# A change to a kernel

A Trainium2 kernel in raw Bass. Each change is traced through the code before it is run; then its result is given, and at the end why.

## The inputs

From the reference program:

~~~python
D_MODEL = 2048
BATCH = 1
SEQ = 256
DEPTH = 2
CHUNK = 64
Q_BLOCK = 128
D_DIFF = D_MODEL // 2
DIFF_HEAD_DIM = 128
DIFF_QK_HALF = DIFF_HEAD_DIM // 2
N_DIFF_HEADS = D_DIFF // DIFF_HEAD_DIM
DIFF_SCALE = 1.0 / math.sqrt(DIFF_QK_HALF)
D_POOL = D_MODEL // 4
POOL_WINDOWS = (2, 4, 8, 16)
N_POOL_GROUPS = len(POOL_WINDOWS)
POOL_GROUP = D_POOL // N_POOL_GROUPS
CONV_CH = D_MODEL // 4
CONV_K = 31
D_IN = 3 * D_DIFF + D_POOL + 2 * CONV_CH
D_MIX = D_DIFF + D_POOL + CONV_CH
D_FF = ((8 * D_MODEL // 3 + 127) // 128) * 128
FFN_CONV_K = 3
RMS_EPS = 1e-6
LN_EPS = 1e-5
kernel_name = "hybrid_diffattn_pool_conformer_convffn"
_drawn_inputs = setup_inputs
def setup_inputs(seed: int = 0) -> dict:
    key = jax.random.key(seed)
    ks = jax.random.split(key, 24)
    f32 = jnp.float32
    nrm = lambda k, shape, scale: jax.random.normal(k, shape, f32) * scale
    L = DEPTH
    return {
        "x": jax.random.normal(ks[0], (BATCH, SEQ, D_MODEL), f32),
        "norm_mix": 1.0 + nrm(ks[1], (L, D_MODEL), 0.05),
        "w_in": nrm(ks[2], (L, D_MODEL, D_IN), D_MODEL ** -0.5),
        "lam_q1": nrm(ks[3], (L, DIFF_QK_HALF), 0.1),
        "lam_k1": nrm(ks[4], (L, DIFF_QK_HALF), 0.1),
        "lam_q2": nrm(ks[5], (L, DIFF_QK_HALF), 0.1),
        "lam_k2": nrm(ks[6], (L, DIFF_QK_HALF), 0.1),
        "diff_head_gain": 1.0 + nrm(ks[7], (L, N_DIFF_HEADS, DIFF_HEAD_DIM), 0.05),
        "pool_w": nrm(ks[8], (L, N_POOL_GROUPS, POOL_GROUP, POOL_GROUP), POOL_GROUP ** -0.5),
        "pool_scale": 1.0 + nrm(ks[9], (L, D_POOL), 0.1),
        "conv_dw_w": nrm(ks[10], (L, CONV_K, CONV_CH), CONV_K ** -0.5),
        "conv_dw_b": nrm(ks[11], (L, CONV_CH), 0.02),
        "conv_ln_g": 1.0 + nrm(ks[12], (L, CONV_CH), 0.05),
        "conv_ln_b": nrm(ks[13], (L, CONV_CH), 0.02),
        "conv_pw_w": nrm(ks[14], (L, CONV_CH, CONV_CH), CONV_CH ** -0.5),
        "conv_pw_b": nrm(ks[15], (L, CONV_CH), 0.02),
        "w_out": nrm(ks[16], (L, D_MIX, D_MODEL), D_MIX ** -0.5),
        "norm_ffn": 1.0 + nrm(ks[17], (L, D_MODEL), 0.05),
        "w_ffn_in": nrm(ks[18], (L, D_MODEL, 2 * D_FF), D_MODEL ** -0.5),
        "ffn_conv_w": nrm(ks[19], (L, FFN_CONV_K, D_FF), FFN_CONV_K ** -0.5),
        "ffn_conv_b": nrm(ks[20], (L, D_FF), 0.02),
        "w_ffn_out": nrm(ks[21], (L, D_FF, D_MODEL), D_FF ** -0.5),
        "final_norm": 1.0 + nrm(ks[22], (D_MODEL,), 0.05),
    }
def setup_inputs(seed=0):
    import zlib
    import numpy as np
    out = dict(_drawn_inputs(seed))
    spreads = {}
    factors = {'conv_dw_b': 3.396, 'conv_ln_b': 7.193, 'conv_pw_b': 4.502, 'ffn_conv_b': 4.652}
    for name, (base, spread) in spreads.items():
        noise = np.random.default_rng([zlib.crc32(name.encode()), seed]).standard_normal(out[name].shape)
        drawn = base * np.exp(spread * noise) if base else spread * noise
        out[name] = __import__('jax').numpy.asarray(drawn.astype(out[name].dtype))
    for name, factor in factors.items():
        out[name] = (out[name] * factor).astype(out[name].dtype)
    return out
~~~

## The kernel

This version passes the check below. Parts that the changes do not touch are left out, as marked.

~~~python
import math
LAYERS = 2
DM = 2048
S = 256
P = 128
KC = DM // P
NH = 8
HALF = 64
CHUNK = 64
FF = 5504
FC = FF // P
POOL_WINDOWS = (2, 4, 8, 16)
CONV_K = 31
PAD = CONV_K - 1
NT = 4
RING = 4
# ... lines 17 to 19 left out
CV, CG, V0, Q0, K0, Q1, K1, V1, PO = range(9)
A_TILES = (4, 4, 2, 4, 4, 4, 4, 2, 4)
A_BANKS = ((0, 1, 2, 3), (5, 6, 7, 0), (4, 5), (1, 2, 3, 0), (4, 5, 6, 7), (1, 2, 3, 0), (1, 2, 3, 0), (2, 3), (0, 1, 2, 3))
# ... lines 23 to 33 left out
TA = [sum(A_TILES[:g]) for g in range(9)]
# ... lines 35 to 37 left out
TD = TT + 2 * NT
TILES = TD + 16
CREDIT = 8
DONE0, SLOT0 = 1, 1
LO0 = 1
P_NF, P_NN, P_HG, P_PS, P_DW = 0, 16, 32, 40, 44
# ... lines 44 to 46 left out
P_LI = P_FF + 4 * FC
NPAR = P_LI + 2
P_LAM = NPAR
K_ND, K_ID, K_ON, K_IC = 0, 256, 384, 512
NCON = K_IC + 4 * 16
# ... lines 52 to 58 stand in the diff
WARM = 9
# ... lines 60 to 66 stand in the diff
    for j in range(CJ):
        ends += [(C0 + 16 * j + 7, TC + 8 * j + 3), (C0 + 16 * j + 15, TC + 8 * j + 7)]
# ... lines 69 to 72 left out
SLOT_INCS = PIECES - len(ENDS)
def slot_count(idx):
# ... lines 75 to 81 stand in the diff
    from concourse import mybir
    from contextlib import ExitStack
    f32, f32r = mybir.dt.float32, mybir.dt.float32r
    ALU, ACT, AX = mybir.AluOpType, mybir.ActivationFunctionType, mybir.AxisListType
    ctx = ExitStack()
    with ctx:
        def sb(name, shape, dt=f32, where=ctx):
            return where.enter_context(nc.sbuf_tensor(name, shape, dt))
# ... lines 90 to 95 stand in the diff
        gains = sb("gains", [P, DM])
# ... lines 97 to 102 stand in the diff
        con = sb("con", [P, NCON])
        par = sb("par", [P, NPAR + 1])
        credit = sb("credit", [P, 2])
# ... lines 106 to 117 stand in the diff
            kT = sb("kT", [P, NH, S], f32, mixers)
            v = sb("v", [P, 2, NH * P], f32, mixers)
            glu = sb("glu", [P, NT, PAD + S], f32, mixers)
# ... lines 121 to 144 stand in the diff
        lam_in, lam_prod = lam_all[:, 0:256], lam_all[:, 256:384]
        quarter_of = [y[:], gt[:, :, 0:S], qT[:, 0:4, :], kT[:, 0:4, :]]
        dist, ident, ones = con[:, K_ND:K_ND + S], con[:, K_ID:K_ID + P], con[:, K_ON:K_ON + P]
# ... lines 148 to 151 left out
        acc_done = sem("acc_done")
        evacuated = sem("evacuated")
# ... lines 154 to 165 left out
        zeros_ready = sem("zeros_ready")
        lam_loaded = sem("lam_loaded")
# ... lines 168 to 174 stand in the diff
        glu_ready = sem("glu_ready")
# ... lines 176 to 182 stand in the diff
        lnstd_ready = sem("lnstd_ready")
        normed = sem("normed")
        swish_ready = sem("swish_ready")
        pw_done = sem("pw_done")
        chi_ready = sem("chi_ready")
        mixc_ready = sem("mixc_ready")
        qkv_ready = sem("qkv_ready")
# ... lines 190 to 202 stand in the diff
        head_rms = sem("head_rms")
        head_scaled = sem("head_scaled")
# ... lines 205 to 233 left out
        class Steps:
# ... lines 235 to 238 left out
            def step(self, ins):
                ins.then_inc(self.sem, 1)
                self.n += 1
            def settle(self, back=0):
                self.eng.wait_ge(self.sem, self.base + self.n - back)
        block = ctx.enter_context(nc.Block())
        @block.sync
        def _(sp):
# ... lines 247 to 254 stand in the diff
                             .rearrange("o p c -> p (o c)")).then_inc(raw_landed[s], 16)
            with sp.Fori(1, LAYERS * PIECES // RING) as r:
# ... lines 257 to 260 left out
            for t in range(2):
                sp.wait_ge(front_scaled[t], 1)
                sp.dma_start(outT[:, t, 0:FRONT], xt[:, t, 0:FRONT]).then_inc(stored[t], 16)
            for t in range(2):
                sp.wait_ge(back_scaled, t + 1)
                sp.dma_start(outT[:, t, FRONT:DM], xt[:, t, FRONT:DM]).then_inc(stored[2 + t], 16)
            for q in range(4):
                sp.wait_ge(stored[q], 16)
        @block.scalar
        def _(act):
            def gain_hi(c, gains):
                nc.scalar.activation(xg[:, c, 0:S], x[:, c, :], ACT.Copy,
# ... lines 273 to 284 stand in the diff
            act.wait_ge(half_landed, 16)
            high_half(0, 0, PIECE // 2, half_hi)
# ... lines 287 to 291 left out
            act.wait_ge(x_loaded[1], 16)
# ... lines 293 to 295 left out
            for l in range(LAYERS):
# ... lines 297 to 314 left out
                def halves(tile, banks, scales=(1.0,) * NT):
                    for i, b in enumerate(banks):
                        act.wait_ge(acc_done, l * TILES + tile + i + 1 + DONE0)
                        nc.scalar.activation(half[:, i, :], ps[b][:, S:2 * S], ACT.Copy,
                                             scale=scales[i]).then_inc(half_ready, 1)
# ... lines 320 to 331 left out
                def rms(n):
                    act.wait_ge(stat_done, l * 2 + n + 1)
                    w = S + 2 if n == 0 else S
                    nc.scalar.activation(rstd[:, 0:w], ps[4][:, 0:w], ACT.Sqrt, bias=eps[:, 0:1],
                                         scale=1.0 / DM).then_inc(rms_ready, 1)
# ... lines 337 to 341 left out
                def at(idx, fn, *args):
                    hooks.setdefault(idx, []).append((fn, args))
# ... lines 344 to 348 left out
                def load_params():
                    act.wait_ge(evacuated, l * TILES + CREDIT)
# ... lines 351 to 355 left out
                def load_pointwise():
                    act.dma_start(pw_sb[:], pww[bass.ds(l, 1)].rearrange("o p c n -> p (o c) n")) \
# ... lines 358 to 361 left out
                def lam_exps():
                    act.wait_ge(params_loaded, (l + 1) * 16)
                    act.wait_ge(lam_dots, l + 1)
                    nc.scalar.activation(sm[:, 0, 0:2], mx[:, 0, 0:2], ACT.Exp).then_inc(lam_exp, 1)
# ... lines 366 to 374 stand in the diff
                def ln_std():
                    act.wait_ge(lnsq_done, l + 1)
                    nc.scalar.activation(y[:, 0, :], MISC, ACT.Sqrt, bias=eps[:, 1:2],
                                         scale=1.0 / (4 * P)).then_inc(lnstd_ready, 1)
                def swish():
                    act.wait_ge(normed, l + 1)
                    for i in range(4):
# ... lines 382 to 389 stand in the diff
                    for b in range(2):
                        for m in range(2):
# ... lines 392 to 404 stand in the diff
                        act.wait_ge(head_done, l * NH + h)
                    nc.scalar.activation(attT[:], AT[:, 0:3 * P], ACT.Copy).then_inc(attT_ready, 1)
                def evac_v(g):
                    act.wait_ge(rstd_ready, l * 2 + 1)
                    hd = 0 if g == V0 else 4 * P
                    for t in range(2):
                        act.wait_ge(acc_done, l * TILES + TA[g] + t + 1 + DONE0)
                        nc.scalar.activation(v[:, t, hd:hd + 4 * P], ps[A_BANKS[g][t]][:], ACT.Copy,
                                             scale=rstd[:, S + t:S + t + 1]).then_inc(evacuated, 1)
                def first_taps():
                    act.wait_ge(params_loaded, (l + 1) * 16)
                    act.wait_ge(glu_ready, l + 1)
                    for i in range(NT):
# ... lines 418 to 437 stand in the diff
                    nc.scalar.activation(hr[:, 4 * q:4 * q + 4, :], hs[:, 4 * q:4 * q + 4, :], ACT.Sqrt,
                                         bias=eps[:, 0:1], scale=1.0 / P).then_inc(head_rms, 1)
                def head_hi(h, region):
                    act.wait_ge(headT_done, l * NH + h + 1)
                    nc.scalar.activation(mix[:, h, 0:S], region, ACT.Copy,
                                         scale=par[:, P_HG + h:P_HG + h + 1]).then_inc(hhi_ready, 1)
                def pool_hi(*tiles):
                    for i in tiles:
                        act.wait_ge(pool_done, l * 4 + i + 1)
                        nc.scalar.activation(mix[:, 8 + i, 0:S], POOLED[i], ACT.Copy,
                                             scale=par[:, P_PS + i:P_PS + i + 1]).then_inc(phi_ready, 1)
                def copy_turned(u):
                    g, t = divmod(u, 2)
                    act.wait_ge(x_turned, u + 1)
                    nc.scalar.activation(xt[:, t, g * COLS:g * COLS + COLS], ps[6 + t][:], ACT.Copy).then_inc(x_copied, 1)
# ... lines 453 to 466 left out
                def gate_taps(j, nt):
                    act.wait_ge(gate_ready, l * FFG + j + 1)
                    for i in range(nt):
                        col = P_FF + (j * NT + i) * 4
                        nc.scalar.activation(y[:, i, :], gt[:, i, 2:S + 2], ACT.Identity,
                                             bias=par[:, bass.ds(col + 3, 1)],
                                             scale=par[:, bass.ds(col + 2, 1)]).then_inc(tap_ready, 1)
                def gate_silu(j, nt):
                    act.wait_ge(taps_done, l * FC + j * NT + nt)
                    nc.scalar.activation(y[:, 0:nt, :], y[:, 0:nt, :], ACT.Silu).then_inc(silu_ready, 1)
                def up_halves(j, tile, nt):
                    act.wait_ge(evacuated, l * TILES + tile + CREDIT)
                    halves(tile, [4 + i for i in range(nt)])
                def hidden_hi(j, nt):
                    act.wait_ge(hid_ready, l * FFG + j + 1)
                    nc.scalar.activation(hidden[:, bass.ds(j * NT, nt), 0:S], half[:, 0:nt, :],
                                         ACT.Copy).then_inc(hidhi_ready, 1)
                for idx, load in ((6, load_params), (7, load_lam), (10, load_pointwise), (12, load_poolw)):
                    at(idx, load)
                for q, (idx, late) in enumerate(((5, B0 + 11), (6, B0 + 19), (7, B0 + 27), (7, C0 + 3))):
                    at(idx, square_quarter, 0, q)
                    at(late, square_quarter, 1, q)
# ... lines 489 to 516 stand in the diff
                    if g not in (V0, V1):
# ... lines 518 to 531 left out
                else:
# ... lines 533 to 535 left out
                    for g in range(3):
# ... lines 537 to 555 stand in the diff
                run(5, C0 + 21)
                with act.Fori(1, CJ) as j:
                    own = {}
                    pair_hooks(lambda k, *f: own.setdefault(k, []).append(f), j, 0, j * 8 + TC, 8, NT)
                    for rel in range(5, 21):
                        old = C0 + rel - RING
                        count = (("tile", l * TILES + j * 8 + ENDS[old] + 1 + DONE0) if old in ENDS else
# ... lines 563 to 572 left out
            nc.scalar.activation(rt[:], rt[:], ACT.Sqrt, bias=eps[:, 0:1], scale=1.0 / DM).then_inc(token_rms, 1)
# ... lines 574 to 576 left out
        def _(dve):
            st = Steps(dve, dve_step)
            step, settle = st.step, st.settle
# ... lines 580 to 602 left out
            for l in range(LAYERS):
# ... lines 604 to 609 left out
                def add_halves(tile, banks, dst, h0, scales=None):
                    for i, b in enumerate(banks):
                        dve.wait_ge(half_ready, l * HALVES + h0 + i + 1)
                        if scales:
                            ins = nc.vector.scalar_tensor_tensor(out=dst[i], in0=ps[b][:, 0:S], scalar=scales[i],
                                                                 in1=half[:, i, :], op0=ALU.mult, op1=ALU.add)
                        else:
                            ins = nc.vector.tensor_tensor(dst[i], ps[b][:, 0:S], half[:, i, :], ALU.add)
# ... lines 618 to 637 left out
                def fold_quarters(n):
# ... lines 639 to 641 left out
                    nc.vector.tensor_tensor(ssq[:], y[:, 0, :], y[:, 1, :], ALU.add).then_inc(ssq_ready, 1)
                def make_glu():
                    dve.wait_ge(gated, l + 1)
                    settle()
                    nc.vector.tensor_tensor(glu[:, :, PAD:], glu[:, :, PAD:], half[:], ALU.mult).then_inc(glu_ready, 1)
                taps = [(k, i) for k in range(1, CONV_K) for i in range(NT)]
                def conv(a, b):
                    for n in range(a, b):
                        k, i = taps[n]
                        w = par[:, P_DW + i * CONV_K + k:P_DW + i * CONV_K + k + 1]
                        if k == 1:
                            dve.wait_ge(first_tap, l * NT + i + 1)
                        else:
                            settle(NT - 1 - (i if k == CONV_K - 1 else 0))
                        ins = nc.vector.scalar_tensor_tensor(out=gt[:, i, 0:S], in0=glu[:, i, k:k + S], scalar=w,
                                                             in1=gt[:, i, 0:S], op0=ALU.mult, op1=ALU.add)
                        if k == CONV_K - 1:
                            ins.then_inc(conv_done, 1)
# ... lines 660 to 668 stand in the diff
                    settle()
                    nc.vector.tensor_tensor(gt[:, :, 0:S], gt[:, :, 0:S], y[:, 1:2, :].to_broadcast([P, NT, S]),
# ... lines 671 to 677 stand in the diff
                    t, h = (qT, kT)[g in (K0, K1)], (0 if g in (Q0, K0) else 4)
                    add_halves(TA[g], A_BANKS[g], [t[:, h + i, :] for i in range(NT)], H0[g],
                               HEAD_SCALE[g] if g in HEAD_SCALE else None)
# ... lines 681 to 686 stand in the diff
                    dve.wait_ge(scores_done, l * NH + h + 1)
                    nc.vector.memset(held[:], 0.0)
                    for b in range(2):
                        for m, bank in enumerate((S0, S1)):
                            sl = slice(b * P, P + 2 * P * b)
                            nc.vector.tensor_tensor_reduce(
                                out=E[:, h % 2, m, sl], in0=bank[:, sl], in1=dist[:, P * (1 - b):S],
                                scale=2.0 ** -(h + 1), scalar=3.0e38, op0=ALU.add, op1=ALU.min,
                                accum_out=mx[:, h, 2 * b + m:2 * b + m + 1]).then_inc(max_ready, 1)
                def inverse_sums(h):
# ... lines 697 to 714 stand in the diff
                    settle()
                    dve.wait_ge(head_copied, l * NH + 4 * q + 4)
# ... lines 717 to 723 stand in the diff
                                                   scalar=par[:, P_HG + h:P_HG + h + 1], in1=mix[:, h, 0:S],
                                                   op0=ALU.mult, op1=ALU.subtract).then_inc(mixh_ready, 1)
                def evac_pool():
                    add_halves(TA[PO], A_BANKS[PO], [glu[:, i, PAD:] for i in range(NT)], H0[PO])
                    nc.vector.tensor_tensor(glu[:, :, PAD:], glu[:, :, PAD:], rbc(NT), ALU.mult).then_inc(pool_in, 1)
# ... lines 729 to 733 left out
                def windows():
                    step(nc.vector.tensor_tensor(sums2[:, :, 1:W], glu[:, 0:2, 1:W], glu[:, 0:2, 0:W - 1], ALU.add))
                    settle()
# ... lines 737 to 805 left out
                def gate_taps(j, nt):
                    for k in (1, 0):
                        for i in range(nt):
# ... lines 809 to 813 left out
                            ins = nc.vector.scalar_tensor_tensor(out=y[:, i, :], in0=gt[:, i, k:k + S],
# ... lines 815 to 828 left out
                def hidden_lo(j, nt):
                    dve.wait_ge(hidhi_ready, l * FFG + j + 1)
                    nc.vector.tensor_tensor(hidden[:, bass.ds(j * NT, nt), S:2 * S], half[:, 0:nt, :],
                                            hidden[:, bass.ds(j * NT, nt), 0:S], ALU.subtract).then_inc(hidden_ready, 1)
# ... lines 833 to 836 left out
                def at(idx, fn, *args):
                    hooks.setdefault(idx, []).append((fn, args))
# ... lines 839 to 848 left out
                at(11, inverse_rms, 0)
# ... lines 850 to 869 stand in the diff
                    at(8 * g + 9, evac_qk, g)
# ... lines 871 to 878 left out
                at(76, scale_heads, 1)
# ... lines 880 to 970 left out
        def _(pe):
# ... lines 972 to 974 left out
            for l in range(LAYERS):
# ... lines 976 to 982 left out
                def at(idx, fn, *args):
                    hooks.setdefault(idx, []).append((fn, args))
                def arrived(idx, j=None):
                    pe.wait_ge(lo_ready, l * PIECES + idx + 1 + LO0)
                def group(piece0, tile, free, banks, nk, moving, ready=None, rel0=None, hook=True):
# ... lines 988 to 995 left out
                    for batch in batches:
# ... lines 997 to 1002 left out
                        for n in range(0, len(order), 2):
# ... lines 1004 to 1017 left out
                            for m, (p, blk, k, i) in enumerate(pair):
                                last = low_product(banks[i], (rel0 + p) % RING, blk, moving(k), k == nk - 1)
# ... lines 1020 to 1027 left out
                def v_group(piece0, tile, free, banks):
                    for p in range(8):
# ... lines 1030 to 1034 left out
                        for n, (kk, t) in enumerate(order):
# ... lines 1036 to 1044 left out
                            last = nc.tensor.matmul(bank, xl, wh, start=False, stop=k == KC - 1)
                            if k == KC - 1:
                                last.then_inc(acc_done, 1)
                            elif n == 3:
                                last.then_inc(slot_free, 1)
                        for fn, args in hooks.get(piece0 + p, ()):
                            fn(*args)
                def mm(out, lhsT, rhs, first=True, last=True):
                    return nc.tensor.matmul(out, lhsT, rhs, start=first, stop=last)
                def stats(n):
                    pe.wait_ge(consts_loaded, 16)
                    pe.wait_ge(ssq_ready, l * 2 + n + 1)
                    pe.wait_ge(evacuated, l * TILES + (TC if n else 0) + CREDIT)
                    last = mm(ps[4][:, 0:S], ones, ssq[:])
                    if n == 0:
                        mm(ps[4][:, S:S + 1], ssq[:, 0:P], ones[:, 0:1])
                        last = mm(ps[4][:, S + 1:S + 2], ssq[:, P:S], ones[:, 0:1])
                    last.then_inc(stat_done, 1)
                def ln_sum():
                    pe.wait_ge(presummed, l * 2 + 1)
                    mm(MISC, ones, sq[:, 0, :]).then_inc(lnsum_done, 1)
# ... lines 1066 to 1079 stand in the diff
                    if h == 0:
                        pe.wait_ge(rstd_ready, l * 2 + 1)
                    else:
                        pe.wait_ge(max_ready, 4 * (l * NH + h))
                    for b in range(2):
                        for m, bank in enumerate((S0, S1)):
                            rows = slice(HALF * m, HALF * m + HALF)
                            last = mm(bank[:, b * P:P + 2 * P * b], qT[rows, h, b * P:b * P + P],
                                      kT[rows, h, 0:P * (b + 1)])
                    last.then_inc(scores_done, 1)
                def transpose_att(h):
                    pe.wait_ge(att_ready, l * 16 + 2 * h + 2)
# ... lines 1092 to 1098 stand in the diff
                    if h in (0, 4):
                        pe.wait_ge(evacuated, l * TILES + TA[V0 if h == 0 else V1] + 2 + CREDIT)
                    hd = slice(h * P, h * P + P)
                    mm(OUT[:, 0:P], attT[:, 0:P], v[:, 0, hd])
                    mm(OUT[:, P:S], attT[:, P:2 * P], v[:, 0, hd], True, False)
                    mm(OUT[:, P:S], attT[:, 2 * P:3 * P], v[:, 1, hd], False, True).then_inc(head_done, 1)
                def transpose_head(h, region):
                    pe.wait_ge(head_scaled, l * 16 + 2 * h + 2)
                    if h < 2:
                        pe.wait_ge(max_ready, 4 * (l * NH + NH))
                    elif h < 4:
                        pe.wait_ge(mixh_ready, l * NH + h - 1)
                    else:
                        pe.wait_ge(mixp_ready, l * 4 + h - 3)
                    for b in range(2):
                        last = nc.tensor.transpose(region[:, b * P:b * P + P], qT[:, h, b * P:b * P + P], ident)
                    last.then_inc(headT_done, 1)
                def pool_products(*tiles):
                    pe.wait_ge(poolw_landed, (l + 1) * 16)
                    for i in tiles:
                        pe.wait_ge(pooled_ready, l * 6 + (3 if i < 2 else 6))
                        if i == 0:
                            pe.wait_ge(mixh_ready, l * NH + 4)
                        elif i == 2:
                            pe.wait_ge(mixc_ready, l * 4 + 4)
                        elif i == 3:
                            pe.wait_ge(head_sq, l * 16 + 16)
                        mm(POOLED[i], poolw_sb[:, i, :], half[:, i, :]).then_inc(pool_done, 1)
# ... lines 1127 to 1143 stand in the diff
                    return xg[:, k, :]
# ... lines 1145 to 1147 left out
                for g in range(9):
                    free = [last_tile[b] for b in A_BANKS[g]]
                    if g == V0:
                        pe.wait_ge(rms_ready, l * 2 + 1)
                    if g in (V0, V1):
                        v_group(8 * g, TA[g], free, A_BANKS[g])
                    else:
                        group(8 * g, TA[g], free, A_BANKS[g], KC, x_moving, x_from(0) if g == 0 else None)
                    for i, b in enumerate(A_BANKS[g]):
# ... lines 1157 to 1182 left out
                def turn_x(u):
# ... lines 1184 to 1188 left out
                    for i in range(NT):
                        last = nc.tensor.transpose(ps[6 + t][:, i * P:i * P + P], x[:, 4 * g + i, t * P:t * P + P], ident)
# ... lines 1191 to 1240 left out
    xT = np.ascontiguousarray(a["x"][0].T.reshape(KC, P, S).transpose(1, 0, 2))
# ... lines 1242 to 1291 left out
    return dict(xT=xT, wstream=wstream, params=params, lamv=np.ascontiguousarray(lamv), consts=consts,
                poolw=poolw, pww=pww, gain_rows=np.ascontiguousarray(a["final_norm"].reshape(1, DM)))
# ... lines 1294 to 1305 left out
~~~

## The check

Each version is built for the chip and then run in the instruction-level simulator with its race detector on. The run must end, and the outputs must be finite and agree with the reference within bounds. A version can fail by a data race, a semaphore race, a deadlock, NaN or inf, wrong values, a read of memory that it has not written, or a refusal by the build. The simulator fills memory that was never written with NaN and refuses most reads of bytes that still belong to an earlier tile.

## Change 1, to the kernel above

~~~diff
--- before.py
+++ after.py
@@ -52,7 +52,7 @@
 HEAD_SCALE = {g: tuple(2.0 ** (h + i + 1) for i in range(4)) for g, h in ((Q0, 0), (Q1, 4))}
 SCORE_AT = (41, 44, 47, 50, 57, 60, 62, 65)
 VALUES_AT = (47, 50, 53, 56, 64, 66, 68, 71)
-LN_AT = 60
+LN_AT = 61
 TAPS_AT = dict(zip(range(19, 60), (4, 4, 3, 4, 4, 3, 4, 4, 3, 4, 4, 3, 4, 3, 0, 2, 4, 4, 3, 4, 4, 3, 0, 3, 3, 2, 4, 3, 1, 3,
                                    0, 0, 2, 3, 0, 4, 4, 3, 0, 4, 6)))
 assert sum(TAPS_AT.values()) == (CONV_K - 1) * NT
@@ -60,7 +60,7 @@
 COLS = NT * P
 FRONT = 3 * COLS
 FIRST_X = 4
-X_LOADS = {0: 0, 2: 1, 4: 2, 8: 3, 12: 4}
+X_PARTS = ((0, 2), (2, 2), (4, 2), (6, 2), (8, 4), (12, 4))
 def group_ends():
     ends = [(g * 8 + 7, TA[g] + A_TILES[g] - 1) for g in range(9)]
     ends += [(B0 + 8 * g + 7, TB + 4 * g + 3) for g in range(4)]
@@ -75,7 +75,7 @@
     return idx + 1 - sum(1 for e in ENDS if e <= idx)
 def lam_init(l):
     return 0.8 - 0.6 * math.exp(-0.3 * l)
-STEPS = {"dve": 226, "loop": 5, "pool": 5}
+STEPS = {"dve": 235, "loop": 5, "pool": 5}
 SEEN = {}
 def program(nc, xT, wstream, params, lamv, consts, poolw, pww, gain_rows, outT):
     import concourse.bass as bass
@@ -90,6 +90,7 @@
         def sem(name):
             return ctx.enter_context(nc.semaphore(name))
         x = sb("x", [P, KC, S])
+        sb("offset0", [P, 16])
         with ExitStack() as until_ffn_out:
             xg = sb("xg", [P, KC, 2 * S], f32r, until_ffn_out)
         xt = sb("xt", [P, 2, DM])
@@ -97,6 +98,8 @@
         ss = sb("ss", [P, 2, NT])
         rt = sb("rt", [P, 2])
         sb("rest", [P, KC * 2 * S - 3 * DM - 16])
+        ssq = sb("ssq", [P, S])
+        sb("offset1", [P, 240])
         raw = sb("raw", [P, RING, PIECE])
         whi = sb("whi", [P, RING, PIECE], f32r)
         wlo = sb("wlo", [P, RING, PIECE], f32r)
@@ -106,12 +109,14 @@
         held = sb("held", [P, 2])
         eps = sb("eps", [P, 2])
         rstd = sb("rstd", [P, S + 2])
-        ssq = sb("ssq", [P, S])
         win1 = sb("win1", [P, 2, PAD + S])
         sq = sb("sq", [P, 2, S])
         half = sb("half", [P, NT, S])
         gt = sb("gt", [P, NT, S + 2])
         y = sb("y", [P, NT, S])
+        sb("offset2", [P, 264])
+        until_last_ffn = ExitStack()
+        sb("offset3", [P, 16], f32, until_last_ffn)
         with ExitStack() as mixers:
             mix = sb("mix", [P, KC, 2 * S], f32r, mixers)
             qT = sb("qT", [P, NH, S], f32, mixers)
@@ -121,24 +126,25 @@
             pw_sb = sb("pw_sb", [P, 4, 4 * P], f32, mixers)
             poolw_sb = sb("poolw_sb", [P, 4, P], f32, mixers)
             E = sb("E", [P, 2, 2, 3 * P], f32, mixers)
-            att = sb("att", [P, 3 * P], f32, mixers)
+            att = sb("att", [P, 2, 3 * P], f32, mixers)
             attT = sb("attT", [P, 3 * P], f32, mixers)
             junk = sb("junk", [P, 2, P], f32, mixers)
             win0 = sb("win0", [P, 2, PAD + S], f32, mixers)
             mx = sb("mx", [P, NH, 4], f32, mixers)
             sm = sb("sm", [P, NH, 4], f32, mixers)
             rs = sb("rs", [P, NH, 4], f32, mixers)
+            ratio = sb("ratio", [P, NH, 2], f32, mixers)
             hs = sb("hs", [P, NH, 2], f32, mixers)
             hr = sb("hr", [P, NH, 2], f32, mixers)
-        with ExitStack() as until_last_ffn:
-            hidden0 = sb("hidden0", [P, FC, 2 * S], f32r, until_last_ffn)
-        sb("offset", [P, 496])
+        hidden0 = sb("hidden0", [P, FC, 2 * S], f32r, until_last_ffn)
+        until_last_ffn.close()
         hidden1 = sb("hidden1", [P, FC, 2 * S], f32r)
         hidden_of = (hidden0, hidden1)
         ps = [ctx.enter_context(nc.psum_tensor(f"bank{b}", [P, 512], f32)) for b in range(8)]
         S0, S1, AT = ps[4], ps[5], ps[6]
         OUT = AT[:, 0:S]
         MISC = ps[7][:, 0:S]
+        PWISE = (ps[7][:, 0:S], ps[7][:, S:2 * S])
         POOLED = [ps[4][:, 0:S], ps[5][:, 0:S], MISC, ps[6][:, 0:S]]
         HEADS = POOLED
         lam_all = E[:, 0].rearrange("p m k -> p (m k)")
@@ -168,7 +174,7 @@
         lam_dots = sem("lam_dots")
         lam_exp = sem("lam_exp")
         consts_loaded, gain_loaded = sem("consts_loaded"), sem("gain_loaded")
-        x_loaded = [sem(f"x_loaded{s}") for s in range(5)]
+        x_loaded = [sem(f"x_loaded{s}") for s in range(len(X_PARTS))]
         pointwise_landed, poolw_landed = sem("pointwise_landed"), sem("poolw_landed")
         gate_scaled = sem("gate_scaled")
         gated = sem("gated")
@@ -176,7 +182,6 @@
         conv_done = sem("conv_done")
         presummed = sem("presummed")
         lnsum_done = sem("lnsum_done")
-        mean_ready = sem("mean_ready")
         centred = sem("centred")
         squared = sem("squared")
         lnsq_done = sem("lnsq_done")
@@ -190,13 +195,10 @@
         scores_done = sem("scores_done")
         max_ready = sem("max_ready")
         exp_ready = sem("exp_ready")
-        norms_ready = sem("norms_ready")
-        first_map = sem("first_map")
         att_ready = sem("att_ready")
         attT_done = sem("attT_done")
         attT_ready = sem("attT_ready")
         head_done = sem("head_done")
-        head_inverse = sem("head_inverse")
         head_copied = sem("head_copied")
         first_tap = sem("first_tap")
         head_sq = sem("head_sq")
@@ -247,8 +249,14 @@
             sp.dma_start(par[:, P_NN:P_NN + KC], params[LAYERS][:, 0:KC]).then_inc(gain_loaded, 16)
             sp.dma_start(raw[:, 0, 0:PIECE // 2], wstream[0, :, 0:PIECE // 2]).then_inc(half_landed, 16)
             sp.dma_start(raw[:, 0, PIECE // 2:], wstream[0, :, PIECE // 2:]).then_inc(raw_landed[0], 16)
+            def load_x(part):
+                c, n = X_PARTS[part]
+                sp.dma_start(x[:, c:c + n, :], xT[:, c:c + n, :]).then_inc(x_loaded[part], 16)
             for s in range(1, RING):
+                load_x(s)
                 sp.dma_start(raw[:, s, :], wstream[s, :, :]).then_inc(raw_landed[s], 16)
+            for part in (4, 5):
+                load_x(part)
             def load(r, s):
                 sp.wait_ge(lo_ready, r * RING + (s - RING + 1) + LO0)
                 sp.dma_start(raw[:, s, :], wstream[bass.ds(r * RING + s, 1), :, :]
@@ -273,12 +281,9 @@
                                      scale=par[:, gains + c:gains + c + 1]).then_inc(xhi_ready, 1)
             def high_half(s, a, b, done):
                 nc.scalar.activation(whi[:, s, a:b], raw[:, s, a:b], ACT.Copy).then_inc(done, 1)
-            x_parts = ((0, 2), (2, 2), (4, 4), (8, 4), (12, 4))
-            for s, (c, n) in enumerate(x_parts):
-                act.dma_start(x[:, c:c + n, :], xT[:, c:c + n, :]).then_inc(x_loaded[s], 16)
-                if s == 0:
-                    act.wait_ge(evacuated, CREDIT)
-                    nc.scalar.activation(credit[:, 0:1], eps[:, 0:1], ACT.Copy)
+            act.dma_start(x[:, 0:2, :], xT[:, 0:2, :]).then_inc(x_loaded[0], 16)
+            act.wait_ge(evacuated, CREDIT)
+            nc.scalar.activation(credit[:, 0:1], eps[:, 0:1], ACT.Copy)
             act.wait_ge(gain_loaded, 16)
             act.wait_ge(x_loaded[0], 16)
             gain_hi(0, P_NN)
@@ -366,9 +371,6 @@
                 def sigmoid():
                     act.wait_ge(gate_scaled, l + 1)
                     nc.scalar.activation(half[:], half[:], ACT.Sigmoid).then_inc(gated, 1)
-                def ln_mean():
-                    act.wait_ge(lnsum_done, l + 1)
-                    nc.scalar.activation(y[:, 0, :], MISC, ACT.Copy, scale=1.0 / (4 * P)).then_inc(mean_ready, 1)
                 def ln_square():
                     act.wait_ge(centred, l + 1)
                     nc.scalar.activation(y[:], gt[:, :, 0:S], ACT.Square).then_inc(squared, 1)
@@ -382,8 +384,8 @@
                         nc.scalar.activation(gt[:, i, 0:S], gt[:, i, 0:S], ACT.Silu, bias=par[:, P_LB + i:P_LB + i + 1],
                                              scale=par[:, P_LG + i:P_LG + i + 1]).then_inc(swish_ready, 1)
                 def pw_hi(i):
-                    act.wait_ge(pw_done, l * 4 + i + 1)
-                    nc.scalar.activation(mix[:, 12 + i, 0:S], MISC, ACT.Identity,
+                    act.wait_ge(pw_done, l * 2 + i // 2 + 1)
+                    nc.scalar.activation(mix[:, 12 + i, 0:S], PWISE[i % 2], ACT.Identity,
                                          bias=par[:, P_PB + i:P_PB + i + 1]).then_inc(chi_ready, 1)
                 def exps(h):
                     act.wait_ge(max_ready, 4 * (l * NH + h + 1))
@@ -392,13 +394,6 @@
                             e = E[:, h % 2, m, b * P:P + 2 * P * b]
                             nc.scalar.activation(e, e, ACT.Exp, bias=mx[:, h, 2 * b + m:2 * b + m + 1], scale=-1.0,
                                                  accum_out=sm[:, h, 2 * b + m:2 * b + m + 1]).then_inc(exp_ready, 1)
-                def scale_first(h):
-                    act.wait_ge(norms_ready, l * NH + h + 1)
-                    if h:
-                        act.wait_ge(attT_done, l * NH + h)
-                    for b in range(2):
-                        nc.scalar.activation(att[:, b * P:P + 2 * P * b], E[:, h % 2, 0, b * P:P + 2 * P * b], ACT.Copy,
-                                             scale=rs[:, h, 2 * b:2 * b + 1]).then_inc(first_map, 1)
                 def copy_attT(h):
                     act.wait_ge(attT_done, l * NH + h + 1)
                     if h:
@@ -418,20 +413,13 @@
                         nc.scalar.activation(gt[:, i, 0:S], glu[:, i, 0:S], ACT.Identity,
                                              bias=par[:, P_DB + i:P_DB + i + 1],
                                              scale=par[:, P_DW + i * CONV_K:P_DW + i * CONV_K + 1]).then_inc(first_tap, 1)
-                def scale_heads(a, b):
-                    act.wait_ge(head_inverse, l + 1)
-                    act.wait_ge(head_copied, l * NH + 4)
-                    for h in range(a, b):
-                        for t in range(2):
-                            o = qT[:, h, t * P:t * P + P]
-                            nc.scalar.activation(o, o, ACT.Copy, scale=hr[:, h, t:t + 1]).then_inc(head_scaled, 1)
                 def head_squares(h):
                     act.wait_ge(head_done, l * NH + h + 1)
                     nc.scalar.activation(qT[:, h, :], OUT, ACT.Copy).then_inc(head_copied, 1)
                     if h:
                         act.wait_ge(head_sq, l * 16 + 2 * h)
                     for b in range(2):
-                        nc.scalar.activation(junk[:, b, :], OUT[:, b * P:b * P + P], ACT.Square,
+                        nc.scalar.activation(junk[:, b, :], OUT[:, b * P:b * P + P], ACT.Square, scale=rs[:, h, 2 * b:2 * b + 1],
                                              accum_out=hs[:, h, b:b + 1]).then_inc(head_sq, 1)
                 def heads_rms(q):
                     act.wait_ge(head_sq, l * 16 + 8 * q + 8)
@@ -489,28 +477,23 @@
                 at(11, rms, 0)
                 at(13, lam_exps)
                 at(19, first_taps)
-                for g in (V0, V1):
-                    at(8 * g + 9, evac_v, g)
-                for i in range(4):
-                    at(LN_AT + 12 + i, pw_hi, i)
+                at(8 * V0 + 9, evac_v, V0)
                 for h in range(NH):
                     n = SCORE_AT[h]
+                    at(VALUES_AT[h] + 3, head_squares, h)
                     at(n + 4, exps, h)
-                    at(n + 6, scale_first, h)
                     at(n + 8, copy_attT, h)
-                    at(VALUES_AT[h] + 3, head_squares, h)
-                at(63, heads_rms, 0)
-                at(64, scale_heads, 0, 2)
-                at(65, scale_heads, 2, 4)
                 at(VALUES_AT[7] + 4, heads_rms, 1)
                 at(18, sigmoid)
-                at(LN_AT + 3, ln_mean)
                 at(LN_AT + 4, ln_square)
-                at(LN_AT + 8, ln_std)
-                at(LN_AT + 9, swish)
+                at(70, heads_rms, 0)
+                at(70, ln_std)
+                at(70, swish)
                 for h in range(4):
-                    at(71 + 3 * (h // 2), head_hi, h, HEADS[h % 2])
+                    at(73 + 2 * (h // 2), head_hi, h, HEADS[h % 2])
                     at(79 + h // 2, head_hi, 4 + h, HEADS[h])
+                for i in range(4):
+                    at(73 + 3 * (i // 2), pw_hi, i)
                 at(77, pool_hi, 0, 1)
                 at(78, pool_hi, 2, 3)
                 for g in range(9):
@@ -537,19 +520,20 @@
                         at(D0 + DP * (g + 1) + 3, token_squares, g)
                 act.wait_ge(slot_free, l * SLOT_INCS + SLOT0)
                 hi(2, 2)
-                act.wait_ge(x_loaded[X_LOADS[4]], 16)
+                act.wait_ge(x_loaded[2], 16)
                 act.wait_ge(evacuated, l * TILES + CREDIT - 4)
                 gain_hi(4, P_NN)
                 gain_hi(5, P_NN)
                 act.wait_ge(acc_done, l * TILES + DONE0)
                 hi(3, 3)
+                act.wait_ge(x_loaded[3], 16)
                 gain_hi(6, P_NN)
                 gain_hi(7, P_NN)
-                act.wait_ge(x_loaded[X_LOADS[8]], 16)
+                act.wait_ge(x_loaded[4], 16)
                 for c in range(8, 12):
                     gain_hi(c, P_NN)
                 run(4, 5)
-                act.wait_ge(x_loaded[X_LOADS[12]], 16)
+                act.wait_ge(x_loaded[5], 16)
                 act.wait_ge(evacuated, l * TILES + CREDIT)
                 for c in range(12, KC):
                     gain_hi(c, P_NN)
@@ -660,9 +644,10 @@
                         else:
                             step(ins)
                 def ln_centre():
-                    dve.wait_ge(mean_ready, l + 1)
-                    nc.vector.tensor_tensor(gt[:, :, 0:S], gt[:, :, 0:S], y[:, 0:1, :].to_broadcast([P, NT, S]),
-                                            ALU.subtract).then_inc(centred, 1)
+                    dve.wait_ge(lnsum_done, l + 1)
+                    nc.vector.scalar_tensor_tensor(out=gt[:, :, 0:S], in0=MISC[:, None, :].to_broadcast([P, NT, S]),
+                                                   scalar=-1.0 / (4 * P), in1=gt[:, :, 0:S],
+                                                   op0=ALU.mult, op1=ALU.add).then_inc(centred, 1)
                 def ln_scale():
                     dve.wait_ge(lnstd_ready, l + 1)
                     step(nc.vector.reciprocal(y[:, 1, :], y[:, 0, :]))
@@ -671,7 +656,7 @@
                                             ALU.mult).then_inc(normed, 1)
                 def pw_lo(i):
                     dve.wait_ge(chi_ready, l * 4 + i + 1)
-                    nc.vector.scalar_tensor_tensor(out=mix[:, 12 + i, S:2 * S], in0=MISC,
+                    nc.vector.scalar_tensor_tensor(out=mix[:, 12 + i, S:2 * S], in0=PWISE[i % 2],
                                                    scalar=par[:, P_PB + i:P_PB + i + 1], in1=mix[:, 12 + i, 0:S],
                                                    op0=ALU.add, op1=ALU.subtract).then_inc(mixc_ready, 1)
                 def evac_qk(g):
@@ -681,6 +666,12 @@
                     scale = HALF ** -0.5 if t is qT else -1.0
                     nc.vector.scalar_tensor_tensor(out=t[:, h:h + 4, :], in0=t[:, h:h + 4, :], scalar=scale,
                                                    in1=rbc(NT), op0=ALU.mult, op1=ALU.mult).then_inc(qkv_ready, 1)
+                def evac_v(g):
+                    hd = 0 if g == V0 else 4 * P
+                    for t in range(2):
+                        dve.wait_ge(acc_done, l * TILES + TA[g] + t + 1 + DONE0)
+                        nc.vector.tensor_scalar(v[:, t, hd:hd + 4 * P], ps[A_BANKS[g][t]][:], rstd[:, S + t:S + t + 1], None,
+                                                ALU.mult).then_inc(evacuated, 1)
                 def maxes(h):
                     if h == 0:
                         dve.wait_ge(consts_loaded, 16)
@@ -697,18 +688,19 @@
                     dve.wait_ge(exp_ready, l * 32 + 4 * h + 4)
                     step(nc.vector.reciprocal(rs[:, h, :], sm[:, h, :]))
                     settle()
-                    r2 = rs[:, h, :].rearrange("p (b m) -> p b m", m=2)[:, :, 1]
-                    nc.vector.tensor_scalar(r2, r2, par[:, P_LAM:P_LAM + 1], None, ALU.mult).then_inc(norms_ready, 1)
+                    sums, inverses = (t[:, h, :].rearrange("p (b m) -> p b m", m=2) for t in (sm, rs))
+                    step(nc.vector.scalar_tensor_tensor(out=ratio[:, h, :], in0=sums[:, :, 0],
+                                                        scalar=par[:, P_LAM:P_LAM + 1], in1=inverses[:, :, 1],
+                                                        op0=ALU.mult, op1=ALU.mult))
                 def combine(h):
+                    settle()
+                    if h > 1:
+                        dve.wait_ge(attT_done, l * NH + h - 1)
                     for b in range(2):
-                        dve.wait_ge(first_map, l * 16 + 2 * h + b + 1)
                         sl = slice(b * P, P + 2 * P * b)
-                        nc.vector.scalar_tensor_tensor(out=att[:, sl], in0=E[:, h % 2, 1, sl],
-                                                       scalar=rs[:, h, 2 * b + 1:2 * b + 2], in1=att[:, sl],
+                        nc.vector.scalar_tensor_tensor(out=att[:, h % 2, sl], in0=E[:, h % 2, 1, sl],
+                                                       scalar=ratio[:, h, b:b + 1], in1=E[:, h % 2, 0, sl],
                                                        op0=ALU.mult, op1=ALU.add).then_inc(att_ready, 1)
-                def inverse_heads():
-                    dve.wait_ge(head_rms, l * 2 + 1)
-                    nc.vector.reciprocal(hr[:, 0:4, :], hr[:, 0:4, :]).then_inc(head_inverse, 1)
                 def scale_heads(q):
                     dve.wait_ge(head_rms, l * 2 + q + 1)
                     step(nc.vector.reciprocal(hr[:, 4 * q:4 * q + 4, :], hr[:, 4 * q:4 * q + 4, :]))
@@ -717,7 +709,8 @@
                     for h in range(4 * q, 4 * q + 4):
                         for b in range(2):
                             o = qT[:, h, b * P:b * P + P]
-                            nc.vector.tensor_scalar(o, o, hr[:, h, b:b + 1], None, ALU.mult).then_inc(head_scaled, 1)
+                            nc.vector.tensor_scalar(o, o, hr[:, h, b:b + 1], rs[:, h, 2 * b:2 * b + 1],
+                                                    ALU.mult, ALU.mult).then_inc(head_scaled, 1)
                 def head_lo(h, region):
                     dve.wait_ge(hhi_ready, l * NH + h + 1)
                     nc.vector.scalar_tensor_tensor(out=mix[:, h, S:2 * S], in0=region,
@@ -850,20 +843,21 @@
                 at(13, scale_conv_values)
                 at(12, lam_products)
                 at(14, lam_and_gains)
-                for i in range(4):
-                    at(LN_AT + 12 + i, pw_lo, i)
                 for h in range(NH):
                     n = SCORE_AT[h]
                     at(n + 3, maxes, h)
                     at(n + 5, inverse_sums, h)
                     at(n + 6, combine, h)
-                at(64, inverse_heads)
+                at(71, scale_heads, 0)
                 at(18, make_glu)
+                at(8 * V1 + 9, evac_v, V1)
                 at(LN_AT + 3, ln_centre)
-                at(LN_AT + 8, ln_scale)
+                at(70, ln_scale)
                 for h in range(4):
-                    at(71 + 3 * (h // 2), head_lo, h, HEADS[h % 2])
+                    at(73 + 2 * (h // 2), head_lo, h, HEADS[h % 2])
                     at(79 + h // 2, head_lo, 4 + h, HEADS[h])
+                for i in range(4):
+                    at(73 + 3 * (i // 2), pw_lo, i)
                 for g in (CV, CG):
                     at(8 * g + 9, evac_c, g)
                 for g in (Q0, K0, Q1, K1):
@@ -1066,14 +1060,15 @@
                 def ln_sq():
                     pe.wait_ge(presummed, l * 2 + 2)
                     mm(MISC, ones, sq[:, 0, :]).then_inc(lnsq_done, 1)
-                def pointwise(d):
-                    if d == 0:
+                def pointwise(pair):
+                    if pair == 0:
                         pe.wait_ge(pointwise_landed, (l + 1) * 16)
                         pe.wait_ge(swish_ready, l * 4 + 4)
                     else:
-                        pe.wait_ge(mixc_ready, l * 4 + d)
-                    for c in range(4):
-                        last = mm(MISC, pw_sb[:, c, d * P:d * P + P], gt[:, c, 0:S], c == 0, c == 3)
+                        pe.wait_ge(mixc_ready, l * 4 + 2)
+                    for d in (2 * pair, 2 * pair + 1):
+                        for c in range(4):
+                            last = mm(PWISE[d % 2], pw_sb[:, c, d * P:d * P + P], gt[:, c, 0:S], c == 0, c == 3)
                     last.then_inc(pw_done, 1)
                 def scores(h):
                     pe.wait_ge(qkv_ready, l * 4 + (2 if h < 4 else 4))
@@ -1092,7 +1087,7 @@
                     if h:
                         pe.wait_ge(head_sq, l * 16 + 2 * h)
                     for n in range(3):
-                        last = nc.tensor.transpose(AT[:, n * P:n * P + P], att[:, n * P:n * P + P], ident)
+                        last = nc.tensor.transpose(AT[:, n * P:n * P + P], att[:, h % 2, n * P:n * P + P], ident)
                     last.then_inc(attT_done, 1)
                 def values(h):
                     pe.wait_ge(attT_ready, l * NH + h + 1)
@@ -1127,17 +1122,17 @@
                 at(8, stats, 0)
                 at(LN_AT, ln_sum)
                 at(LN_AT + 5, ln_sq)
-                for i in range(4):
-                    at(LN_AT + 9 + i, pointwise, i)
                 for h in range(NH):
                     at(SCORE_AT[h] + 5, transpose_att, h)
                     at(VALUES_AT[h], values, h)
                 for h in range(NH):
                     at(SCORE_AT[h], scores, h)
+                for pair in range(2):
+                    at(70 + 2 * pair, pointwise, pair)
                 at(74, pool_products, 0, 1)
                 at(75, pool_products, 2, 3)
                 for h in range(4):
-                    at(68 + 3 * (h // 2), transpose_head, h, HEADS[h % 2])
+                    at(70 + h // 2, transpose_head, h, HEADS[h % 2])
                     at(76 + h // 2, transpose_head, 4 + h, HEADS[h])
                 at(C0 + 6, stats, 1)
                 def x_moving(k):
~~~

### Trace

1. Hunks in order.
- `LN_AT` 60 to 61; `X_PARTS` replaces `X_LOADS`; `STEPS["dve"]` 226 to 235.
- SBUF: pads `offset0..3`, `ssq` moved, `att` becomes [P,2,3P], new `ratio`, `hidden0` starts after `offset3`.
- `PWISE` is the two halves of bank 7.
- `x_loaded` has 6 semaphores; `mean_ready`, `norms_ready`, `first_map`, `head_inverse` go.
- x parts 1 to 5 load from SP, part 0 from ACT; ACT waits renumbered.
- ACT: `ln_mean`, `scale_first`, `scale_heads` removed; `pw_hi` waits per pair; `head_squares` scales by `rs`; `evac_v` for V0 only; hooks moved.
- DVE: `ln_centre` reads `MISC`; new `evac_v` for V1; `ratio`; new `combine`; `scale_heads` for both q.
- PE: `pointwise` by pair at 70 and 72; `transpose_head` 0 to 3 at 70 and 71.

2. Step count. Old `inverse_sums` had one `step`, the new one has two: plus 8 for eight heads. `scale_heads(0)` adds one `step` where `inverse_heads` had none. 226 + 8 + 1 = 235, equal to the new constant.

3. x loads. Parts cover chunks 0-1, 2-3, 4-5, 6-7, 8-11, 12-15. `gain_hi(4)`, `(5)` follow `x_loaded[2]`; 6, 7 follow `x_loaded[3]`; 8-11 follow `[4]`; 12-15 follow `[5]`. Each DMA has its own semaphore, waited at 16. Any DVE wait on `x_loaded` would stand in lines left out.

4. Arithmetic. `rs[2b]` = 1/s0, `rs[2b+1]` = 1/s1, `ratio` = s0·lam/s1. New `att` = E1·ratio + E0 = s0 times the old `att`. `OUT` carries s0 per query partition; `Square` with `scale=rs[:, h, 2b]` removes it from `hs`, and `scale_heads` multiplies by `hr` and `rs[2b]`. `ln_centre` gives gt − sum/512, as before. Values agree.

5. Legality. `ln_centre` has one PSUM tensor input; the Trainium skill's page "PSUM — Partial Sum Buffer" allows VectorE at most one. `scale_heads` has two fp32 pointer scalars, the same dtype. `pointwise` finishes the four matmuls of d before `start` of d+1 clears bank 7's bits, so no open group is broken.

6. Is `rs` ordered before ACT reads it in `head_squares`? Reciprocal `step`, then `settle()` in `combine`, `att_ready`, `transpose_att`, `attT_done`, `copy_attT`, `attT_ready`, `values`, `head_done`, which `head_squares` waits on. The chain is complete. Within DVE, `ratio` is read after the `settle()` opening `combine`.

7. `att` slots. `combine(h)` writes `att[:, h % 2]`, last read by transpose h−2, whose `attT_done` value is l·8 + h − 1. For h = 2 the wait is 1, for h = 7 it is 6: exactly that. `E[h % 2, 0]` was read by ACT before, now by DVE in `combine(h)` at n+6, and rewritten by `maxes(h+2)` on DVE: h = 0 at 47 against 50; h = 4 at 63 against 65; h = 5 at 66 against 68. Each time `inverse_sums(h+1)` and its settles stand between in program order.

8. Bank 7, statistics. `ln_sum` (PE 61) writes `MISC`; `ln_centre` (DVE 64) reads after `lnsum_done`; `ln_square` waits `centred`; `ln_sq` (66) waits `presummed` l·2+2, whose producer is left out. `ln_std` reads `MISC` at 70, `ln_scale` follows `lnstd_ready`, `swish` follows `normed`, and `pointwise(0)` waits `swish_ready` l·4+4. So the PE write of both halves follows the `ln_std` read.

9. Bank 7, evacuation. `pw_done` now counts two per layer. Hooks: i = 0, 1 at 73; i = 2, 3 at 76, on both engines. Layer 0 on ACT at 73:
- `pw_hi(0)`: wait `pw_done` ≥ 1, read `ps[7][:, 0:256]`, `chi_ready` becomes 1.
- `pw_hi(1)`: wait `pw_done` ≥ 0 + 0 + 1 = 1, already met, read `ps[7][:, 256:512]`.
On DVE, `pw_lo(0)` waits `chi_ready` ≥ 1 only and reads `ps[7][:, 0:256]`. Does anything order `pw_lo(0)` against `pw_hi(1)`? `pw_hi` has one wait, on `pw_done`; no wait on `mixc_ready`. `pw_lo(0)` does not wait for `chi_ready` ≥ 2. In the old code the chain `pw_lo(i)`, `mixc_ready`, `pointwise(i+1)`, `pw_done`, `pw_hi(i+1)` serialised the two engines; the wait `mixc_ready, l * 4 + d` that formed it is gone.

10. Is that a fault? Both operands span all 128 partitions of bank 7, all four quadrants. The PSUM page of the Trainium skill states that ScalarE and VectorE on one bank and quadrant collide even read against read and at disjoint columns, raising the collision error with wrong read data. Both are released by the end of `pw_hi(0)`, so they may overlap in time; DVE first has `head_lo(0)`, `head_lo(1)` at 73, which may delay it but order nothing against `pw_hi(1)`. The same holds for `pw_hi(3)` and `pw_lo(2)` at 76. The pair is unordered on every schedule. No byte is written by either, so it is a bank conflict and not a byte hazard.

11. PE against the readers. `pointwise(1)` waits `mixc_ready` l·4+2, after `pw_lo(1)`, which follows `pw_hi(1)`. `pool_products` i = 2 waits `mixc_ready` l·4+4. Those writes are covered.

12. Deadlock? PE 70: `pointwise(0)` needs ACT 70 and DVE 70; `transpose_head(0)` needs `head_scaled` 2 from DVE 71, which needs `head_rms` from ACT 70 and `head_copied` 4 from hook 59. PE 71 `transpose_head(2)` needs `mixh_ready` 1 from DVE 73 after `head_hi(0)` at ACT 73; PE 72 needs `pw_lo(1)` at DVE 73. ACT 73 runs `head_squares` and `copy_attT(7)`, needing `attT_done` 8 from PE 70. `values(7)` precedes the transposes at PE 71. How far ACT and DVE run ahead of PE depends on `run` and the piece ring, left out; the old offset `pw_lo(i)` at 72+i feeding PE 70+i was two, and here it is again two at most.

13. `head_scaled` and `evacuated`. Both q now increment `head_scaled` from DVE in head order, 2h+2 per head. `evacuated` for V1 comes from DVE at 65; `values(4)` at PE 64 waits for it, an offset of one. Whether ACT increments can interleave there lies in omitted lines. `heads_rms(0)` waits `head_sq` 8 while later heads write other `hs` rows.

14. Space cannot be totalled, `PIECE` being left out; `att` grows 1536 bytes, the pads about 2 KiB, and the 496-word `offset` is removed.

15. Weighing. Counts, values and semaphore numbers close. The one open item on the printed lines is steps 9 and 10: ACT `pw_hi(1)` and DVE `pw_lo(0)` read bank 7 with nothing ordering them, in layer 0 at hook 73. A bank conflict counts as a data race, and it stands on every schedule, above the possible hang or space refusal. The doubt is whether two reads of disjoint columns are reported. The forecast is failure by a PSUM bank conflict.

Verdict before the run: it fails with a data race (chance of passing: 42 in 100).

### Result

The version failed with a data race.

~~~text
PsumBankConflict: PSUM bank conflict (core 0): DVE READ(bank7) and the earlier Activation READ(bank7) both use PSUM bank 7, partitions 0-31, and nothing orders them: the earlier instruction is Activation instruction #207 and engine DVE is only synchronized with Activation instructions through #206.
Prior Instruction I-571 : ACT Activation wait:S[pw_done]>=1 out=[dt.float32r@mix_set+6656:[[8192, 128], [1, 256]]] in=[dt.float32@bank7_set+256:[[512, 128], [1, 256]], dt.float32@par_set+181:[[359, 128], [1, 1]], 1, 0] func=ActivationFunctionType.Identity  update:S[chi_ready]++1
Current Instruction I-3314 : DVE TensorScalarPtr wait:S[chi_ready]>=1 out=[dt.float32r@mix_set+6400:[[8192, 128], [1, 256]]] in=[dt.float32@bank7_set:[[512, 128], [1, 256]], dt.float32@par_set+180:[[359, 128], [1, 1]], dt.float32r@mix_set+6144:[[8192, 128], [1, 256]]] op0=AluOpType.add reverse0=False op1=AluOpType.subtract reverse1=False apply_transpose=False is_tensor_scalar_addr=False is_scalar_tensor_tensor=True is_tensor_tensor_scan=False negate_second_output=False  update:S[mixc_ready]++1
~~~

## Trying a fix

Steps 9 and 10 found this fault: the Activation read of bank 7 at offset 256 is `pw_hi(1)`, instruction #207, and the DVE read at offset 0 is `pw_lo(0)`, whose `chi_ready` wait of 1 covers only `pw_hi(0)`, #206. `pw_lo(2)` repeats it; both must wait for their pair's second increment.

~~~diff
--- before.py
+++ after.py
@@ -656,5 +656,5 @@
                                             ALU.mult).then_inc(normed, 1)
                 def pw_lo(i):
-                    dve.wait_ge(chi_ready, l * 4 + i + 1)
+                    dve.wait_ge(chi_ready, l * 4 + 2 * (i // 2) + 2)
                     nc.vector.scalar_tensor_tensor(out=mix[:, 12 + i, S:2 * S], in0=PWISE[i % 2],
                                                    scalar=par[:, P_PB + i:P_PB + i + 1], in1=mix[:, 12 + i, 0:S],
~~~

The waits become 2, 2, 4, 4 per layer, so each `pw_lo` follows both reads of its pair on ACT. `pw_hi(2)` already follows `pw_lo(1)` through `mixc_ready`, `pointwise(1)` and `pw_done`. No count, step or space changes. `pw_hi(1)` needs nothing from `pw_lo(0)`, so no cycle arises. A later fault in layer 1 or at hooks 76 to 80, or wrong values, could still have been hidden, which is the main doubt. Chance of passing: 86 in 100.

The patched version passed the check.

The run confirms that `pw_lo` behind both `chi_ready` increments of its pair removes the conflict and uncovers no other; it settles nothing about the chip. The patch cures the fault and keeps `PWISE` and one `pw_done` per pair. "The waits become 2, 2, 4, 4 per layer" holds for layer 0 only: with `l * 4` they are 6, 6, 8, 8 in layer 1.

## Why change 1 failed

The rule that decides the case stands in the Trainium skill's page "PSUM — Partial Sum Buffer": ScalarE and VectorE on one bank and quadrant collide, read against read and at disjoint columns included. Before the change `pointwise(d)` waited `mixc_ready, l * 4 + d`, so each `pw_hi` after the first followed the previous `pw_lo`. By that page a chip would be harmed whenever the reads overlap: collision error and wrong read data (not run).

The trace in hindsight. The forecast was right. Steps 9 and 10 decided it. Step 12 is false in "ACT 73 runs `head_squares`": `VALUES_AT[h] + 3` gives 71 for head 6 and 74 for head 7, so of the two functions only `copy_attT(7)`, at 65 + 8 = 73, stands at hook 73; the forecast does not rest on it. The message settles the doubt of step 15: reads of disjoint columns are reported. Steps 3, 8, 12, 13 and 14 rested in part on left-out lines; the build was accepted, and the patched version ended without a hang.

To carry over. When two results are packed into the halves of one PSUM bank and signalled with one increment, check that ScalarE and VectorE readers are ordered per bank rather than per column range: list each reader's wait value and see whether it covers every access of the other engine to that bank.
